# A change to a kernel

A Trainium2 kernel in Tile. Each change is traced through the code before it is run; then its result is given, and at the end why.

## The inputs

From the reference program:

~~~python
D_MODEL = 2048
BATCH = 1
SEQ = 256
DEPTH = 1
DEC_BATCH = 8
DEC_SEQ = 8
PAST_LEN = 256
PAGE_SIZE = 128
N_MEM = 256
FOX_HEADS = 8
FOX_HEAD_DIM = 128
FOX_WIDTH = FOX_HEADS * FOX_HEAD_DIM
Q_BLOCK = 128
SSD_HEADS = 16
SSD_HEAD_DIM = 64
SSD_WIDTH = SSD_HEADS * SSD_HEAD_DIM
SSD_GROUPS = 2
SSD_HEADS_PER_GROUP = SSD_HEADS // SSD_GROUPS
SSD_STATE = 128
SSD_CHUNK = 128
CONV_WIDTH = 4
CONV_DIM = SSD_WIDTH + 2 * SSD_GROUPS * SSD_STATE
MIX_WIDTH = FOX_WIDTH + SSD_WIDTH
XATTN_HEADS = 4
XATTN_HEAD_DIM = 128
XATTN_WIDTH = XATTN_HEADS * XATTN_HEAD_DIM
D_FF = 5632
FFN_RESIDUAL = 0.5
EPS = 1e-6
IN_SPLITS = (FOX_WIDTH, 2 * FOX_WIDTH, 3 * FOX_WIDTH, 3 * FOX_WIDTH + FOX_HEADS,
             3 * FOX_WIDTH + FOX_HEADS + SSD_WIDTH,
             3 * FOX_WIDTH + FOX_HEADS + SSD_WIDTH + CONV_DIM)
IN_PROJ_WIDTH = IN_SPLITS[-1] + SSD_HEADS
kernel_name = "fox_ssd_parallel_heads_macaron_decode_step"
~~~

The reference program's inputs, by name, type and shape:

~~~text
x_prompt: float32 [1, 256, 2048]
x_sample: float32 [8, 8, 2048]
cache_fox_k: float32 [1, 20, 128, 8, 128]
cache_fox_v: float32 [1, 20, 128, 8, 128]
cache_fox_logf: float32 [1, 20, 128, 8]
cache_mem_k: float32 [1, 8, 256, 4, 128]
cache_mem_v: float32 [1, 8, 256, 4, 128]
state_ssm: float32 [1, 8, 16, 64, 128]
state_conv: float32 [1, 8, 3, 1536]
page_table: int32 [8, 2]
mem_prompt: float32 [1, 256, 2048]
ffn1_norm: float32 [1, 2048]
ffn1_w_gate: float32 [1, 2048, 5632]
ffn1_w_up: float32 [1, 2048, 5632]
ffn1_w_down: float32 [1, 5632, 2048]
mix_norm: float32 [1, 2048]
w_in: float32 [1, 2048, 5656]
fox_b_f: float32 [1, 8]
fox_q_norm: float32 [1, 128]
fox_k_norm: float32 [1, 128]
conv_w: float32 [1, 4, 1536]
conv_b: float32 [1, 1536]
ssd_dt_bias: float32 [1, 16]
ssd_A_log: float32 [1, 16]
ssd_D: float32 [1, 16]
ssd_out_norm: float32 [1, 1024]
w_out: float32 [1, 2048, 2048]
xattn_norm: float32 [1, 2048]
mem_norm: float32 [1, 2048]
xattn_w_q: float32 [1, 2048, 512]
xattn_w_kv: float32 [1, 2048, 1024]
xattn_q_norm: float32 [1, 128]
xattn_k_norm: float32 [1, 128]
xattn_w_o: float32 [1, 512, 2048]
ffn2_norm: float32 [1, 2048]
ffn2_w_gate: float32 [1, 2048, 5632]
ffn2_w_up: float32 [1, 2048, 5632]
ffn2_w_down: float32 [1, 5632, 2048]
~~~

## The kernel

This version passes the check below. Parts that the changes do not touch are left out, as marked.

~~~python
from contextlib import ExitStack
import numpy as np
import concourse.bass as bass
from concourse import mybir
F32 = mybir.dt.float32
F32R = mybir.dt.float32r
I32 = mybir.dt.int32
AF = mybir.ActivationFunctionType
ALU = mybir.AluOpType
AX = mybir.AxisListType
PSUM = bass.MemoryType.PSUM
P = 128
D = 2048
KD = D // P
TP = 256
TS = 64
T = TP + TS
DFF = 5632
NF = DFF // P
FC = 4
# ... lines 21 to 24 left out
NH = 16
# ... lines 26 to 29 left out
V_G1, V_GM, V_GX, V_GE, V_G2 = 0, 16, 32, 48, 64
# ... lines 31 to 33 left out
NV = 162
C_ID, C_ONE, C_ID2, C_EPS, C_SGN, C_LOW, C_S2 = 0, 128, 256, 320, 321, 322, 323
NC0 = 351
C_MSK, C_MT, C_ES, C_M8, C_TM, C_BM, C_BB = 0, 256, 576, 1088, 1096, 1104, 1112
NC1 = 1144
def constants():
    i = np.arange(P)
    c0 = np.zeros((P, NC0), np.float32)
# ... lines 42 to 53 left out
    c1 = np.zeros((P, NC1), np.float32)
# ... lines 55 to 66 left out
    sc = np.ones(T)
    sc[[0]] = 0.0
    c2 = np.zeros((48, T), np.float32)
    c2[:8] = sc
    sc = np.ones(T)
# ... lines 72 to 78 left out
class Layer:
    def __init__(self, ctx, tc, I, O):
        self.tc, self.nc, self.I, self.O = tc, tc.nc, I, O
        self.ctx = ctx
        self.slot, self.due, self.queue, self.at, self.regs = 0, {}, [], 0, {}
    def pool(self, name, bufs=1, side=None):
# ... lines 85 to 89 left out
    def spawn(self, g, after=1):
        self.due.setdefault(self.slot + after, []).append(g)
# ... lines 92 to 102 left out
    def load(self, dram):
        w = self.g.tile([P, 1024], F32, tag="wr", name="wr", bufs=WR_BUFS)
        self.nc.sync.dma_start(out=w, in_=dram)
        return w
    def unit(self, dram, parts=1):
        g = self.g
        with self.tc.high_priority(offset=AHEAD):
            w = self.load(dram)
            h = g.tile([P, 1024], F32R, tag="wh", name="wh", bufs=WH_BUFS)
            l = g.tile([P, 1024], F32R, tag="wl", name="wl", bufs=WH_BUFS)
            n = 1024 // parts
            for i in range(parts):
                c = slice(i * n, (i + 1) * n)
                self.split(h[:, c], l[:, c], w[:, c])
        return h, l
    def mm3(self, out, wh, wl, xh, xl, first, last):
        mm = self.nc.tensor.matmul
# ... lines 120 to 139 stand in the diff
        if not isinstance(xh, list):
            xh, xl = [xh[:, k, :] for k in ks], [xl[:, k, :] for k in ks]
        i = 0
        for dram in units:
            h, l = self.unit(dram, parts)
            for u in range(8):
                k = ks[i]
                self.mm3(ps[:, :n], h[:, u * P:(u + 1) * P], l[:, u * P:(u + 1) * P], xh[k], xl[k],
                         i == 0, i == len(ks) - 1)
                i += 1
            self.tick()
# ... lines 151 to 157 stand in the diff
            self.split(t[:, :, 0, :], t[:, :, 1, :], w[:, i * 512:(i + 1) * 512].rearrange("p (k c) -> p k c", c=64))
            for u in range(8):
                k = 8 * i + u
                for x in (xh, xl):
                    nc.tensor.matmul(out=ps[:, :T], lhsT=t[:, u].rearrange("p a c -> p (a c)"), rhs=x[:, k, :],
                                     start=k == 0 and x is xh, stop=k == KD - 1 and x is xl)
        self.tick()
        return ps
    def small(self, cols=512, name="sm"):
# ... lines 167 to 181 stand in the diff
            nc.scalar.activation(out=acc, in_=x, func=AF.Square)
        else:
            s = (pool or self.g).tile([P, T], F32, tag="sq", name="sq", bufs=bufs)
            nc.scalar.activation(out=s[:, :n], in_=x, func=AF.Square)
            (eng or nc.gpsimd).tensor_tensor(out=acc, in0=acc, in1=s[:, :n], op=ALU.add)
    def rstd(self, acc, count, tag="r", n=T, pool=None, after=1):
        r = (pool or self.g).tile([P, T], F32, tag=tag, name=tag, bufs=1)
        self.spawn(self.rstd_steps(r, acc, count, n), after)
        return r
    def rstd_steps(self, r, acc, count, n):
        nc = self.nc
        ps = self.small(name="ssq")
        accs = acc if isinstance(acc, list) else [acc]
        for i, a in enumerate(accs):
            nc.tensor.matmul(out=ps[:, :n], lhsT=self.ones, rhs=a, start=i == 0, stop=i == len(accs) - 1)
        nc.scalar.activation(out=r[:, :n], in_=ps[:, :n], func=AF.Sqrt, bias=self.eps, scale=1.0 / count)
        nc.vector.reciprocal(out=r[:, :n], in_=r[:, :n])
        yield 0
    def new_x(self, pool=None):
        g = self.g
        self.xh = (pool or g).tile([P, KD, T], F32R, tag="xa", name="xh")
        self.xl = g.tile([P, KD, T], F32R, tag="xb", name="xl")
        self.acc = g.tile([P, T], F32, tag="acc", name="acc", bufs=2)
    def feed(self, m, x, gain):
        self.split(self.xh[:, m, :], self.xl[:, m, :], x, self.vec[:, gain + m:gain + m + 1])
# ... lines 207 to 213 stand in the diff
                for mp in range(8):
                    h, l = self.unit(wd[c, mp])
                    for m2 in range(2):
                        m = 2 * mp + m2
                        ps = self.small()
                        for k in range(FC):
                            o = (m2 * FC + k) * P
                            self.mm3(ps[:, :T], h[:, o:o + P], l[:, o:o + P], hh[:, k, :], hl[:, k, :], k == 0,
                                     k == FC - 1)
                        nc.vector.scalar_tensor_tensor(out=x[:, m, :], in0=ps[:, :T], scalar=0.5, in1=x[:, m, :],
                                                       op0=ALU.mult, op1=ALU.add)
# ... lines 225 to 227 left out
            for c in range(NCH):
                hh = fp.tile([P, FC, T], F32R, tag="hh", name="hh")
                hl = fp.tile([P, FC, T], F32R, tag="hl", name="hl")
                for j in range(FC):
                    m = c * FC + j
                    def up(parts=1):
                        return self.dense([wgu[1][m, 0], wgu[1][m, 1]], xh, xl, range(KD), T, parts)
                    def gated(pg):
                        a = fp.tile([P, T], F32, tag="a", name="a")
                        nc.vector.tensor_tensor(out=a, in0=pg[:, :T], in1=r, op=ALU.mult)
                        nc.scalar.activation(out=a, in_=a, func=AF.Silu)
                        return a
                    def both(a, pu, j):
                        u = fp.tile([P, T], F32, tag="u", name="u")
                        nc.vector.tensor_tensor(out=u, in0=pu[:, :T], in1=r, op=ALU.mult)
# ... lines 243 to 253 stand in the diff
                    down(*prev)
                prev = (c, hh, hl)
            down(*prev)
    def gates_in(self, ps, r):
        u = self.h.tile([P, T], F32, tag="v", name="u", bufs=2)[:48]
        self.nc.scalar.copy(out=u, in_=ps[64:112, :T])
# ... lines 260 to 266 stand in the diff
        tb = m.tile([P, 2], F32, tag="tb", name="tb")
        nc.vector.tensor_tensor(out=tb[:R, 0:1], in0=vec[:R, V_BIAS:V_BIAS + 1], in1=sgn[:R], op=ALU.mult)
        nc.scalar.activation(out=tb[32:48, 1:2], in_=vec[32:48, V_AL:V_AL + 1], func=AF.Exp)
        nc.vector.tensor_scalar(out=u, in0=u, scalar1=sgn[:R], scalar2=tb[:R, 0:1], op0=ALU.mult, op1=ALU.add)
        e = m.tile([P, T], F32, tag="qk", name="e", bufs=4)[:R]
        nc.vector.scalar_tensor_tensor(out=e, in0=u, scalar=-1.0, in1=u, op0=ALU.mult, op1=ALU.max)
        nc.scalar.activation(out=e, in_=e, func=AF.Exp, scale=-1.0)
        yield 2
        s = m.tile([P, T], F32, tag="qk", name="s", bufs=4)[:R]
        nc.vector.tensor_scalar(out=s, in0=e, scalar1=2.0, scalar2=None, op0=ALU.add)
        nc.vector.reciprocal(out=s, in_=s)
        nc.vector.tensor_tensor(out=s, in0=s, in1=e, op=ALU.mult)
        yield 2
        s2 = m.tile([P, T], F32, tag="qk", name="s2", bufs=4)[:R]
# ... lines 281 to 283 left out
        for n in (15, 13, 11, 9, 7, 5, 3):
            nc.vector.scalar_tensor_tensor(out=q, in0=q, scalar=1.0 / n, in1=s2, op0=ALU.add, op1=ALU.mult)
            if n in (13, 7):
                yield 2
        nc.vector.scalar_tensor_tensor(out=q, in0=q, scalar=1.0, in1=s, op0=ALU.add, op1=ALU.mult)
        nc.vector.tensor_scalar(out=u, in0=u, scalar1=0.0, scalar2=None, op0=ALU.max)
        nc.vector.scalar_tensor_tensor(out=u, in0=q, scalar=2.0, in1=u, op0=ALU.mult, op1=ALU.add)
        yield 2
        m = self.m
        st = self.st
        lg = self.h.tile([P, T], F32, tag="qk", name="lg", bufs=4)
# ... lines 295 to 299 left out
        nc.vector.tensor_scalar(out=lg[32:48], in0=u[32:48], scalar1=tb[32:48, 1:2], scalar2=-1.0, op0=ALU.mult,
                                op1=ALU.mult)
        c2 = self.h.tile([P, T], F32, tag="v", name="c2", bufs=2)
# ... lines 303 to 312 stand in the diff
                                 bias=st[32:48, o + P - 1:o + P])
        av = st[32:48, TP:T].rearrange("p (b t) -> p b t", t=8)
        d = m.tile([P, B, 8], F32, tag="dts", name="dts")
        nc.vector.tensor_tensor(out=d[32:48], in0=av[:, :, 7:8].to_broadcast([16, B, 8]), in1=av, op=ALU.subtract)
        nc.scalar.activation(out=st[96:112, TP:T], in_=d[32:48].rearrange("p b t -> p (b t)"), func=AF.Exp)
        el = m.tile([P, 9], F32, tag="el", name="el")
        nc.scalar.activation(out=el[32:48, 0:1], in_=st[32:48, 255:256], func=AF.Exp)
        nc.scalar.activation(out=el[32:48, 1:9], in_=av[:, :, 7], func=AF.Exp)
        cd = m.tile([P, 9, 16], F32, tag="cdr", name="cdr")
        nc.vector.tensor_tensor(out=cd[32:48], in0=self.ident[32:48, 32:48].unsqueeze(1).to_broadcast([16, 9, 16]),
                                in1=el[32:48].unsqueeze(2).to_broadcast([16, 9, 16]), op=ALU.mult)
        yield 2
        pt = self.small(name="ptg")
        nt = self.nt
        for k in range(3):
            n = P if k < 2 else TS
            nc.tensor.transpose(pt[:n, k * 112:(k + 1) * 112], st[0:112, k * P:k * P + n], self.ident[0:112, 0:112])
# ... lines 330 to 334 left out
        for rows in (slice(0, TS), slice(TS, P)):
            nc.scalar.activation(out=self.es[rows], in_=nt[0:TS, 2, 32:48], func=AF.Exp)
        pc = self.small(name="pcd")
# ... lines 338 to 340 left out
        nc.vector.tensor_tensor_scan(out=self.cp[0:64], data0=self.ones[0:64, 0:1].to_broadcast([64, 264]),
                                     data1=self.lfp[0:64], initial=0.0, op0=ALU.mult, op1=ALU.add)
        yield 2
        pc = self.small(name="pct")
        es = self.c1[0:64, C_ES:C_ES + 512]
# ... lines 346 to 349 left out
        nc.vector.tensor_tensor(out=t, in0=pc[:, 0:32].rearrange("p (a t) -> p a t", t=8),
                                in1=self.c1[:, C_TM:C_TM + 8].unsqueeze(1).to_broadcast([P, 4, 8]), op=ALU.mult)
        nc.vector.tensor_reduce(out=self.ct, in_=t, axis=AX.X, op=ALU.add)
    def conv(self, j, ps, r):
        nc, s, vec = self.nc, self.s, self.vec
# ... lines 355 to 366 left out
        w = [vec[:, V_CW + 4 * j + i:V_CW + 4 * j + i + 1] for i in range(4)]
        cb = vec[:, V_CB + j:V_CB + j + 1]
        nc.scalar.activation(out=ap, in_=pr[:, 0:256], func=AF.Identity, scale=w[0], bias=cb)
        nc.scalar.activation(out=as_, in_=sm[:, :, 0:8], func=AF.Identity, scale=w[0], bias=cb)
        for i in range(1, 4):
            nc.vector.scalar_tensor_tensor(out=ap, in0=pr[:, i:i + 256], scalar=w[i], in1=ap, op0=ALU.mult,
                                           op1=ALU.add)
            nc.vector.scalar_tensor_tensor(out=as_, in0=sm[:, :, i:i + 8], scalar=w[i], in1=as_, op0=ALU.mult,
# ... lines 375 to 380 stand in the diff
        nc, s = self.nc, self.s
        self.bn = s.tile([P, 2, 256], F32, tag="bn", name="bn")
        self.bs = bs = s.tile([P, 2, 256], F32R, tag="bs", name="bs")
        for k, (o, n) in enumerate(self.blocks()):
            pt = self.small(name="ptb")
            for gr in range(2):
                nc.tensor.transpose(pt[:n, gr * P:(gr + 1) * P], self.bc[:, gr, o:o + n], self.ident)
            if k < 2:
                nc.scalar.copy(out=self.bn[:, k, :], in_=pt[:, 0:256])
            else:
                for hf in range(2):
                    own = slice(32 * hf, 32 * hf + 32)
                    for q in (hf, 1 - hf):
                        nc.scalar.copy(out=bs[32 * q:32 * q + 32, hf, :], in_=pt[own, 0:256])
                    for q in (2, 3):
                        nc.vector.tensor_tensor(out=bs[32 * q:32 * q + 32, hf, :], in0=pt[own, 0:256],
                                                in1=bs[own, hf, :].bitcast(F32), op=ALU.subtract)
        self.cb = s.tile([P, 2, T], F32, tag="cb", name="cb")
        self.cm, self.yo = [], []
        for gr in range(2):
            cm = s.tile([P, B, TS], F32, tag="cm", name="cm", bufs=2)
            nc.gpsimd.memset(cm, 0.0)
            self.cm.append(cm)
            dg = cm.rearrange("p b t -> p (b t)")
            dst = bass.AP(dg.tensor, dg.offset, [list(dg.ap[0]), [TS + 8, B], [1, 8]])
            nc.gpsimd.tensor_copy(out=dst, in_=self.bc[:, 2 + gr, TP:T].rearrange("p (b t) -> p b t", t=8))
        yield 1
        for gr in range(2):
            pt = self.small(name="pcb")
            for o, n in self.blocks():
                nc.tensor.matmul(out=pt[:n, o:o + n], lhsT=self.bc[:, gr, o:o + n], rhs=self.bc[:, 2 + gr, o:o + n],
# ... lines 412 to 417 stand in the diff
        for k, (o, n) in enumerate(self.blocks()):
            pt = self.small(name="ptx")
            for j in range(4):
                nc.tensor.transpose(pt[:n, j * P:(j + 1) * P], self.xs[:, 4 * gr + j, o:o + n], self.ident)
            nc.vector.tensor_tensor(
                out=xdt[:n, k, :].rearrange("p (h q) -> p h q", q=64),
                in0=pt[:n].rearrange("p (h q) -> p h q", q=64),
                in1=self.nt[:n, k, 64 + 8 * gr:72 + 8 * gr].unsqueeze(2).to_broadcast([n, 8, 64]), op=ALU.mult)
        xe = []
        for k, n in ((2, TS), (0, P), (1, P)):
            t = s.tile([P, 512], F32, tag="xde", name="xde", bufs=2)
            xe.append(t)
            nc.gpsimd.tensor_tensor(
                out=t[:n].rearrange("p (h q) -> p h q", q=64),
                in0=xdt[:n, k, :].rearrange("p (h q) -> p h q", q=64),
                in1=self.nt[:n, k, 96 + 8 * gr:104 + 8 * gr].unsqueeze(2).to_broadcast([n, 8, 64]), op=ALU.mult)
            if k == 2:
                self.xx = xx = s.tile([P, 2, 512], F32R, tag="xx", name="xx")
                for hf in range(2):
                    own, other = slice(32 * hf, 32 * hf + 32), slice(32 - 32 * hf, 64 - 32 * hf)
                    nc.scalar.copy(out=xx[own, hf, :], in_=t[own])
                    nc.vector.tensor_tensor(out=xx[other, hf, :], in0=t[own], in1=xx[own, hf, :].bitcast(F32),
                                            op=ALU.subtract)
                nc.scalar.copy(out=xx[TS:P], in_=xx[0:TS].bitcast(F32))
        yield 2
        sl = slice(gr * 512, (gr + 1) * 512)
        self.hs = hs = s.tile([P, 512], F32, tag="hs", name="hs")
        ps = self.small(name="pst")
        nc.tensor.matmul(out=ps, lhsT=self.bn[:, 0, gr * P:(gr + 1) * P], rhs=xe[1], start=True, stop=True)
        nc.scalar.copy(out=hs, in_=ps)
        h1 = s.tile([P, 512], F32, tag="xde", name="h1", bufs=2)
        nc.gpsimd.tensor_tensor(out=h1.rearrange("p (h q) -> p h q", q=64), in0=hs.rearrange("p (h q) -> p h q", q=64),
                                in1=self.cd[:, 0, 8 * gr:8 * gr + 8].unsqueeze(2).to_broadcast([P, 8, 64]),
                                op=ALU.mult)
        yield 1
        ps = self.small(name="pst")
        nc.tensor.matmul(out=ps, lhsT=self.bn[:, 1, gr * P:(gr + 1) * P], rhs=xe[2], start=True, stop=True)
        nc.vector.tensor_tensor(out=h1, in0=h1, in1=ps, op=ALU.add)
        nc.sync.dma_start(out=self.O["p_ssm"][:, sl], in_=h1)
    def sample_read(self, gr, b0):
# ... lines 458 to 460 left out
        for b in bs:
            ss.append(s.tile([P, 512], F32, tag="ss", name="ss", bufs=5))
            nc.sync.dma_start(out=ss[-1], in_=self.I["sst"][b, gr])
        yield 2
        if b0 == 0:
            self.pyo = self.long("pyo")
        for n, b in enumerate(bs):
            nc.tensor.matmul(out=self.pyo[64 * n:64 * n + 64], lhsT=self.cm[gr][:, b, :], rhs=ss[n], start=b0 == 0,
                             stop=b0 == B - 2)
        gs = slice(gr * P, (gr + 1) * P)
        bb = []
        for n, b in enumerate(bs):
            mask = self.c1[:, C_BM + b:C_BM + b + 1]
            bb.append(s.tile([P, P], F32R, tag="bh", name="bh", bufs=2))
# ... lines 475 to 477 left out
            nc.gpsimd.tensor_tensor(
                out=sv, in0=sv, in1=self.cd[:, 1 + b, 8 * gr:8 * gr + 8].unsqueeze(2).to_broadcast([P, 8, 64]),
                op=ALU.mult)
        yield 1
        for n, b in enumerate(bs):
            ps = self.small(name="pss")
            nc.tensor.matmul(out=ps, lhsT=bb[n], rhs=self.xx[:, b // 4, :], start=True, stop=True)
            nc.vector.tensor_tensor(out=ss[n], in0=ss[n], in1=ps, op=ALU.add)
            nc.sync.dma_start(out=self.O["s_ssm"][b, gr], in_=ss[n])
            if n == 0:
                yield 1
        if b0 == B - 2:
            yo = s.tile([P, 512], F32, tag="cm", name="yo", bufs=2)
            self.yo.append(yo)
# ... lines 492 to 512 stand in the diff
        for w in ws:
            nc.gpsimd.tensor_tensor(out=w[:, 0:TP], in0=w[:, 0:TP], in1=self.cb[:, gr, 0:TP], op=ALU.mult)
            nc.gpsimd.tensor_tensor(out=w[:TS, TP:T], in0=w[:TS, TP:T], in1=self.cb[:TS, gr, TP:T], op=ALU.mult)
        po = self.small(name="po")
        j4 = j % 4
        nc.tensor.matmul(out=po[:, 0:P], lhsT=self.hs[:, j4 * P:(j4 + 1) * P], rhs=self.bc[:, 2 + gr, P:TP], start=True,
                         stop=True)
        nc.vector.tensor_tensor(out=e, in0=po[:, 0:P], in1=e, op=ALU.mult)
        yield 1
        py = self.small(name="py")
        cs = [slice(64 * (2 * j4 + hh), 64 * (2 * j4 + hh) + 64) for hh in range(2)]
        for k, (o, n) in enumerate(self.blocks()):
            for hh, w in enumerate(ws):
                nc.tensor.matmul(out=py[64 * hh:64 * hh + 64, o:o + n], lhsT=self.xdt[:n, k, cs[hh]],
                                 rhs=w[:n, o:o + n], start=True, stop=k < 2)
        for hh in range(2):
            nc.tensor.matmul(out=py[64 * hh:64 * hh + 64, TP:T], lhsT=self.yo[gr][:, cs[hh]],
                             rhs=self.c0[:, C_ID2:C_ID2 + 64], start=False, stop=True)
        y = self.xs[:, j, :]
        nc.vector.scalar_tensor_tensor(out=y, in0=y, scalar=self.vec[:, V_D + j:V_D + j + 1], in1=py[:, :T],
                                       op0=ALU.mult, op1=ALU.add)
        nc.gpsimd.tensor_tensor(out=y[:, P:TP], in0=y[:, P:TP], in1=e, op=ALU.add)
    def gate(self, j, ps, r, between=None):
# ... lines 536 to 543 left out
    def head_norms(self, vs, gains, outs, spare, n=T):
# ... lines 545 to 549 left out
        for i, s in enumerate(sq):
# ... lines 551 to 554 left out
        nc.scalar.activation(out=rr[:, :n], in_=pss[:, :n], func=AF.Sqrt, bias=self.eps, scale=1.0 / 128)
# ... lines 556 to 558 left out
        nc.vector.scalar_tensor_tensor(out=rs[:, :n], in0=rh[:, :n].bitcast(F32), scalar=self.c0[:, C_LOW:C_LOW + 1],
                                       in1=rr[:, :n], op0=ALU.mult, op1=ALU.add)
        yield 1
        for i, (v, gn, o) in enumerate(zip(vs, gains, outs)):
            pb = self.small(name="pbn")
            nc.tensor.matmul(out=pb[:, :n], lhsT=self.sel[:, 24 + i:25 + i].to_broadcast([P, P]), rhs=rs[:, :n],
                             start=True, stop=True)
            nc.vector.scalar_tensor_tensor(out=o, in0=v, scalar=gn, in1=pb[:, :n], op0=ALU.mult, op1=ALU.mult)
    def softmax_rows(self, pool, x, n, tag):
        nc = self.nc
        mx = pool.tile([P, 4], F32, tag=tag + "mx", name=tag + "mx", bufs=2)
        for i, (src, dst) in enumerate(x):
            nc.vector.tensor_reduce(out=mx[:, i:i + 1], in_=src, axis=AX.X, op=ALU.max, negate=True)
        for i, (src, dst) in enumerate(x):
            nc.scalar.activation(out=dst, in_=src, func=AF.Exp, bias=mx[:, i:i + 1], accum_out=mx[:, 2 + i:3 + i])
        nc.vector.reciprocal(out=mx[:, 2:2 + len(x)], in_=mx[:, 2:2 + len(x)])
        for i, (src, dst) in enumerate(x):
            nc.vector.tensor_scalar(out=dst, in0=dst, scalar1=mx[:, 2 + i:3 + i], scalar2=None, op0=ALU.mult)
    def fox_heads(self, hs, qk, vv):
        gk = self.vec[:, V_FK:V_FK + 1]
        yield from self.head_norms(qk, (self.gq, gk, self.gq, gk), qk,
# ... lines 580 to 588 stand in the diff
        pv = self.small(name="pvt")
        for i, (o, n) in enumerate(self.blocks()):
            nc.tensor.transpose(pv[:n, i * P:(i + 1) * P], v[:, o:o + n], self.ident)
        vn = m.tile([P, TP], F32, tag="vn", name="vn", bufs=2)
# ... lines 593 to 608 stand in the diff
        pt = self.small(name="ppt")
        for i in range(3):
            nc.tensor.transpose(pt[:, i * P:(i + 1) * P], l[:, i * P:(i + 1) * P], self.ident)
        p = m.tile([P, 384], F32, tag="pt", name="pt", bufs=1)
        nc.scalar.copy(out=p, in_=pt[:, 0:384])
        yield 1
        po = self.small(name="pof")
        nc.tensor.matmul(out=po[:, 0:TP], lhsT=vn[:, 0:P], rhs=p[:, 0:TP], start=True, stop=False)
        nc.tensor.matmul(out=po[:, P:TP], lhsT=vn[:, P:TP], rhs=p[:, TP:384], start=False, stop=True)
        self.split(self.fh[:, h, 0:TP], self.fl[:, h, 0:TP], po[:, 0:TP])
    def fox_past(self):
# ... lines 620 to 622 left out
        nc.gpsimd.dma_start(out=ix[0:64], in_=bass.AP(pt.tensor, pt.offset, [[2, 8], [0, 8], [1, 2]]))
        fx = m.tile([P, 2], F32, tag="fx", name="fx")
        nc.vector.tensor_copy(out=fx[0:64], in_=ix[0:64])
        nc.vector.tensor_scalar(out=fx[0:64], in0=fx[0:64], scalar1=8.0, scalar2=self.rowh[0:64], op0=ALU.mult,
                                op1=ALU.add)
        for j in range(2):
            iu = m.tile([P, 1], mybir.dt.uint32, tag="iu%d" % j, name="iu")
            nc.vector.tensor_copy(out=iu[0:64], in_=fx[0:64, j:j + 1])
            nc.gpsimd.indirect_dma_start(out=self.lfp[0:64, j * P:(j + 1) * P], out_offset=None, in_=self.I["clf"],
                                         in_offset=bass.IndirectOffsetOnAxis(ap=iu[0:64, 0:1], axis=0))
# ... lines 633 to 637 left out
    def fox_unit(self, u):
# ... lines 639 to 670 left out
        sc = self.long("scs")
# ... lines 672 to 692 left out
        pt = self.small(name="pts")
# ... lines 694 to 696 left out
        for j in range(2):
            dg = ptm[:, j].rearrange("p h c -> p (h c)")
            dst = bass.AP(dg.tensor, dg.offset, [list(dg.ap[0]), [128, 4], [40, 4], [1, 8]])
            nc.vector.tensor_copy(out=dst, in_=pt[:, j * P:(j + 1) * P].rearrange("p (b h t) -> p b h t", b=4, t=8))
        dg = pnm[0:64].rearrange("p h c -> p (h c)")
        dst = bass.AP(dg.tensor, dg.offset, [list(dg.ap[0]), [32, 4], [136, 4], [1, 8]])
        nc.vector.tensor_copy(out=dst, in_=pt[0:64, 256:384].rearrange("p (b h t) -> p b h t", b=4, t=8))
        yield 2
# ... lines 705 to 714 left out
        nc.scalar.copy(out=os_, in_=po[:, 0:P])
        yield 1
        pt2 = self.small(name="pt2")
        nc.tensor.transpose(pt2[:, 0:P], os_, self.ident)
        o = TP + 8 * b0
        for b in range(4):
            src = pt2[:, 32 * b:32 * b + 32].rearrange("p (h t) -> p h t", t=8)
            self.split(self.fh[:, hs, o + 8 * b:o + 8 * b + 8], self.fl[:, hs, o + 8 * b:o + 8 * b + 8], src)
# ... lines 723 to 729 stand in the diff
            nc.scalar.dma_start(out=self.c1, in_=I["c1"])
            self.gq = m.tile([P, 1], F32, tag="gq", name="gq")
            nc.vector.tensor_scalar(out=self.gq, in0=vec[:, V_FQ:V_FQ + 1], scalar1=SCALE, scalar2=None, op0=ALU.mult)
# ... lines 733 to 739 left out
            self.fl = m.tile([P, H, T], F32R, tag="fl", name="fl")
            self.qs = m.tile([P, H, TS], F32, tag="qs", name="qs")
            self.ks = m.tile([P, H, TS], F32, tag="ks", name="ks")
# ... lines 743 to 749 stand in the diff
            self.cd = m.tile([P, 9, 16], F32, tag="cdb", name="cdb")
            self.ct = m.tile([P, 4], F32, tag="ct", name="ct")
# ... lines 752 to 758 stand in the diff
            def heads(pr):
                qk, vv = [], []
                for h in (2 * pr, 2 * pr + 1):
                    for n in range(3):
                        p = proj(12 + 3 * h + n)
                        t = hp.tile([P, T], F32, tag="qk" if n < 2 else "v", name="qkv", bufs=4 if n < 2 else 2)
                        nc.vector.tensor_tensor(out=t, in0=p[:, :T], in1=r, op=ALU.mult)
                        (qk if n < 2 else vv).append(t)
                    nc.sync.dma_start(out=O["fox_v"][h], in_=t)
                self.spawn(self.fox_heads((2 * pr, 2 * pr + 1), qk, vv))
            with self.pool("h") as hp:
                self.h = hp
                with self.pool("s") as s:
                    self.s = s
                    self.bc = s.tile([P, 4, T], F32, tag="bc", name="bc")
# ... lines 774 to 780 stand in the diff
                            self.spawn(self.bc_prep(), 2)
                        if j == 3:
                            self.spawn(self.group(0), 2)
# ... lines 784 to 819 left out
                    last = self.g.tile([P, T], F32, tag="acc", name="acc", bufs=2)
# ... lines 821 to 859 left out
    def memory_rms(self, a):
        nc, acc = self.nc, self.macc
# ... lines 862 to 870 left out
    def x_sample(self, a, gi):
# ... lines 872 to 891 left out
        sc = self.long("xsc")
# ... lines 893 to 898 left out
        l = a.tile([P, NMEM], F32, tag="xl", name="xl", bufs=2)
# ... lines 900 to 919 left out
        nc.scalar.copy(out=os_, in_=po[:, 0:P])
# ... lines 921 to 924 left out
        for b4 in range(4):
            o = TP + (4 * gi + b4) * 8
            self.split(self.ah[:, :, o:o + 8], self.al[:, :, o:o + 8], src[:, b4])
    def x_scores(self, a, h):
        nc = self.nc
        sc = self.small(name="xps")
        for i in range(2):
            nc.tensor.matmul(out=sc[:, i * NMEM:(i + 1) * NMEM], lhsT=self.xq[:, h, i * P:(i + 1) * P],
                             rhs=self.km[:, h, :], start=True, stop=True)
        l = a.tile([P, 512], F32, tag="xpl", name="xpl", bufs=2)
        self.softmax_rows(a, [(sc[:, i * NMEM:(i + 1) * NMEM], l[:, i * NMEM:(i + 1) * NMEM]) for i in range(2)], 2, "xp")
        yield 2
        pt = self.small(name="xpp")
# ... lines 938 to 942 left out
        nc.scalar.copy(out=p.rearrange("p j t -> p (j t)"), in_=pt)
        self.pp[h] = p
    def x_values(self, h, p):
        nc = self.nc
        po = self.small(name="xpv")
        for j in range(2):
            nc.tensor.matmul(out=po[:, 0:TP], lhsT=self.vm[:, j, h * P:(h + 1) * P], rhs=p[:, j, :], start=j == 0,
                             stop=j == 1)
        self.split(self.ah[:, h, 0:TP], self.al[:, h, 0:TP], po[:, 0:TP])
# ... lines 952 to 958 stand in the diff
            gk = vec[:, V_XK:V_XK + 1]
            self.xq = xq = a.tile([P, XH, T], F32, tag="xq", name="xq")
            self.km = km = a.tile([P, XH, NMEM], F32, tag="km", name="km")
# ... lines 962 to 968 left out
            for _ in self.memory_rms(a):
                pass
            for h in range(XH):
                ps = self.dense([I["wq"][h, 0], I["wq"][h, 1]], xh, xl, range(KD))
# ... lines 973 to 976 left out
            self.spawn(self.head_norms(xqs, [gq] * XH, xqs, spare))
            self.spawn(self.x_sample(a, 0), 1)
            self.spawn(self.x_sample(a, 1), 6)
            for h in range(XH):
                ps = self.dense([I["wk"][h, 0], I["wk"][h, 1]], self.mh, self.ml, range(KD), NMEM)
                nc.vector.tensor_tensor(out=km[:, h, :], in0=ps[:, :NMEM], in1=self.mr[:, :NMEM], op=ALU.mult)
            self.spawn(self.head_norms(kms, [gk] * XH, kms, spare, NMEM))
            self.pp = {}
            for h in range(XH):
                self.spawn(self.x_scores(a, h), 3 + h)
            ps = [self.ps.tile([P, 512], F32, tag="mm", name="mmv", bufs=2) for _ in range(2)]
            for u in range(8):
                wh, wl = self.unit(I["wv"][u])
                for k2 in range(2):
                    k = 2 * u + k2
                    sl = slice(k2 * 512, (k2 + 1) * 512)
                    for i in range(2):
                        ts = slice(i * P, (i + 1) * P)
                        mm = nc.tensor.matmul
# ... lines 996 to 1009 left out
            for mp in range(8):
                wh, wl = self.unit(I["wx"][mp])
                for m2 in range(2):
                    m = 2 * mp + m2
                    ps = self.small()
                    for k in range(XH):
                        o = (m2 * XH + k) * P
                        self.mm3(ps[:, :T], wh[:, o:o + P], wl[:, o:o + P], self.ah[:, k, :], self.al[:, k, :], k == 0,
                                 k == XH - 1)
                    nc.vector.tensor_tensor(out=x[:, m, :], in0=x[:, m, :], in1=ps[:, :T], op=ALU.add)
                    self.feed(m, x[:, m, :], V_G2)
    def run(self):
        tc, nc, I, O = self.tc, self.nc, self.I, self.O
        ctx = self.ctx
        self.g = g = ctx.enter_context(self.pool("g"))
        self.ps = ctx.enter_context(tc.tile_pool(name="ps", bufs=1, space=PSUM))
        self.c0 = c0 = g.tile([P, NC0], F32, tag="c0", name="c0")
        self.vec = g.tile([P, NV], F32, tag="vec", name="vec")
        self.ident = c0[:, C_ID:C_ID + P]
        self.ones = c0[:, C_ONE:C_ONE + P]
        self.eps = c0[:, C_EPS:C_EPS + 1]
        self.sgn = c0[:, C_SGN:C_SGN + 1]
        x1 = nc.dram_tensor("x1_scratch", (KD, P, T), F32, kind="Internal").ap()
        self.new_x()
        with self.pool("x1") as xpool:
            x = xpool.tile([P, KD, T], F32, tag="x", name="x")
# ... lines 1036 to 1067 stand in the diff
        x = self.x
        self.cross()
        self.mpc.__exit__(None, None, None)
        def out(m):
# ... lines 1072 to 1077 left out
WR_BUFS, WH_BUFS = 3, 3
# ... lines 1079 to 1086 left out
def prepare(x_prompt, x_sample, cache_fox_k, cache_fox_v, cache_fox_logf, cache_mem_k, cache_mem_v, state_ssm,
# ... lines 1088 to 1092 left out
    I = {}
    xx = np.concatenate([x_prompt[0], x_sample.reshape(TS, D)])
    I["x"] = c(xx.T.reshape(KD, P, T).transpose(1, 0, 2))
    vec = np.zeros((P, NV), np.float32)
# ... lines 1097 to 1163 left out
    I = {n: nc.dram_tensor(n + "_in", a.shape, mybir.dt.from_np(a.dtype), kind="ExternalInput").ap()
         for n, a in arrays.items()}
# ... lines 1166 to 1170 left out
~~~

## The check

Each version is built for the chip and then run in the instruction-level simulator with its race detector on. The run must end, and the outputs must be finite and agree with the reference within bounds. A version can fail by a data race, a semaphore race, a deadlock, NaN or inf, wrong values, a read of memory that it has not written, or a refusal by the build. The simulator fills memory that was never written with NaN and refuses most reads of bytes that still belong to an earlier tile. Tile gives a tile its slot at its first write; tiles of one tag take their slots in the order in which the code first writes them, while other ready work may be reordered; a deadlock over slots is found when the kernel is built.

## Change 1, to the kernel above

~~~diff
--- before.py
+++ after.py
@@ -120,20 +120,33 @@
         mm(out=out, lhsT=wh, rhs=xh, start=first, stop=False)
         mm(out=out, lhsT=wh, rhs=xl, start=False, stop=False)
         mm(out=out, lhsT=wl, rhs=xh, start=False, stop=last)
-    def first(self, ws, xh, xl, prepare):
-        nc, g = self.nc, self.g
-        ps = self.small(name="first")
-        for i, w in enumerate(ws):
-            h = g.tile([P, 1024], F32R, tag="wh", name="wh", bufs=WH_BUFS)
-            l = g.tile([P, 1024], F32R, tag="wl", name="wl", bufs=WH_BUFS)
+    def first(self, wg, wu, pool, prepare):
+        g, xh, xl = self.g, self.xh, self.xl
+        self.keep = self.tc.keep_in_program_order
+        ps = [self.small(name="first") for _ in range(2)]
+        for i in range(2):
+            parts = []
+            for w, p, t in ((wg[i], g, ("wh", "wl")), (wu[i], pool, ("uh%d" % i, "ul%d" % i))):
+                n = WH_BUFS if p is g else 1
+                parts.append([p.tile([P, 1024], F32R, tag=t[a], name=t[a][:2], bufs=n) for a in range(2)] + [w])
             for u in range(8):
-                k, c = 8 * i + u, slice(u * P, (u + 2) * P)
+                k, c, o = 8 * i + u, slice(u * P, (u + 2) * P), slice(u * P, (u + 1) * P)
                 prepare(k)
                 if u % 2 == 0:
-                    self.split(h[:, c], l[:, c], w[:, c])
-                self.mm3(ps[:, :T], h[:, u * P:(u + 1) * P], l[:, u * P:(u + 1) * P], xh[:, k, :], xl[:, k, :],
-                         k == 0, k == KD - 1)
+                    for h, l, w in parts:
+                        self.split(h[:, c], l[:, c], w[:, c], keep=self.keep)
+                for n in range(3):
+                    for p, (h, l, w) in zip(ps, parts):
+                        self.keep(self.nc.tensor.matmul(
+                            out=p[:, :T], lhsT=(h, l, h)[n][:, o], rhs=(xh, xh, xl)[n][:, k, :],
+                            start=k == 0 and n == 0, stop=k == KD - 1 and n == 2))
         return ps
+    def warm(self, pool):
+        z = pool.tile([P, 512], F32, tag="wz", name="wz", bufs=1)
+        self.nc.vector.memset(z, 0.0)
+        ps = self.small(name="warm")
+        for _ in range(2):
+            self.nc.tensor.matmul(out=ps, lhsT=z[:, 0:P], rhs=z, start=True, stop=True)
     def dense(self, units, xh, xl, ks, n=T, parts=1, ps=None):
         if ps is None:
             ps = self.ps.tile([P, 512], F32, tag="mm", name="mm", bufs=2)
@@ -151,7 +164,7 @@
         return ps
     def narrow(self, dram, xh, xl):
         nc, g = self.nc, self.g
-        ps = self.ps.tile([P, 512], F32, tag="mm", name="mm", bufs=2)
+        ps = self.small(name="nar")
         w = self.load(dram)
         for i in range(2):
             t = g.tile([P, 8, 2, 64], F32R, tag=("wh", "wl")[i], name="wn", bufs=WH_BUFS)
@@ -167,15 +180,15 @@
         return self.ps.tile([P, cols], F32, tag="sm", name=name, bufs=4)
     def long(self, name):
         return self.ps.tile([P, 512], F32, tag="acc", name=name, bufs=2)
-    def split(self, h, l, x, gain=None):
+    def split(self, h, l, x, gain=None, keep=lambda ins: ins):
         nc = self.nc
         if gain is None:
-            nc.scalar.copy(out=h, in_=x)
-            nc.vector.tensor_tensor(out=l, in0=x, in1=h.bitcast(F32), op=ALU.subtract)
+            self.cast = keep(nc.scalar.copy(out=h, in_=x))
+            keep(nc.vector.tensor_tensor(out=l, in0=x, in1=h.bitcast(F32), op=ALU.subtract))
         else:
-            nc.scalar.activation(out=h, in_=x, func=AF.Identity, scale=gain)
-            nc.vector.scalar_tensor_tensor(out=l, in0=x, scalar=gain, in1=h.bitcast(F32), op0=ALU.mult,
-                                           op1=ALU.subtract)
+            self.cast = keep(nc.scalar.activation(out=h, in_=x, func=AF.Identity, scale=gain))
+            keep(nc.vector.scalar_tensor_tensor(out=l, in0=x, scalar=gain, in1=h.bitcast(F32), op0=ALU.mult,
+                                                op1=ALU.subtract))
     def square_into(self, acc, x, first, n=T, eng=None, pool=None, bufs=2):
         nc = self.nc
         if first:
@@ -207,7 +220,7 @@
         self.square_into(self.acc, x, m == 0)
     def ffn(self, x, wgu, wd, finish, pg0=None):
         nc = self.nc
-        r = self.rstd(self.acc, D, after=1 if pg0 is None else 2)
+        r = self.rstd(self.acc, D, after=2 if pg0 is None else 4)
         xh, xl = self.xh, self.xl
         with self.pool("ffn", 2) as fp:
             def down(c, hh, hl):
@@ -243,11 +256,16 @@
                         nc.vector.tensor_tensor(out=u, in0=u, in1=a, op=ALU.mult)
                         self.split(hh[:, j, :], hl[:, j, :], u)
                     if m == 0 and pg0 is not None:
-                        pu0 = up(4)
                         continue
-                    pg = self.dense([wgu[0][m, 0], wgu[0][m, 1]], xh, xl, range(KD))
-                    if m == 1 and pg0 is not None:
-                        both(gated(pg0), pu0, 0)
+                    early = m == (0 if pg0 is None else 1)
+                    pg = self.dense([wgu[0][m, 0], wgu[0][m, 1]], xh, xl, range(KD),
+                                    ps=self.small(name="first") if early else None)
+                    if early:
+                        pu = up()
+                        if pg0 is not None:
+                            both(gated(pg0[0]), pg0[1], 0)
+                        both(gated(pg), pu, j)
+                        continue
                     a = gated(pg)
                     both(a, up(), j)
                 if prev is not None:
@@ -260,7 +278,9 @@
         self.nc.vector.tensor_tensor(out=u, in0=ps[:48, :T], in1=u, op=ALU.add)
         self.nc.vector.tensor_tensor(out=u, in0=u, in1=r[:48], op=ALU.mult)
         return u
-    def gates(self, u):
+    def gates(self, ps, r):
+        u = self.gates_in(ps, r)
+        yield 2
         nc, m = self.nc, self.h
         vec, sgn = self.vec, self.sgn
         R = 48
@@ -303,10 +323,9 @@
         nc.scalar.dma_start(out=c2[0:48], in_=self.I["c2"])
         nc.vector.tensor_tensor_scan(out=st[0:48], data0=c2[0:48], data1=lg[0:48], initial=0.0, op0=ALU.mult,
                                      op1=ALU.add)
+        nc.sync.dma_start(out=self.sums, in_=st[0:48])
         nc.vector.tensor_copy(out=st[64:80], in_=u[32:48])
         yield 2
-        nc.scalar.copy(out=self.hl[0:48], in_=st[0:48])
-        nc.vector.tensor_tensor(out=self.hl[64:112], in0=st[0:48], in1=self.hl[0:48].bitcast(F32), op=ALU.subtract)
         for c in range(2):
             o = c * P
             nc.scalar.activation(out=st[96:112, o:o + P], in_=st[32:48, o:o + P], func=AF.Exp, scale=-1.0,
@@ -375,6 +394,8 @@
                                            op1=ALU.add)
         dst = self.xs[:, j, :] if j < 8 else self.bc[:, j - 8, :]
         nc.scalar.activation(out=dst, in_=a, func=AF.Silu)
+    def spread(self, out, row, n):
+        self.nc.sync.dma_start(out=out, in_=bass.AP(self.sums.tensor, self.sums.offset + row * T, [[0, P], [1, n]]))
     def blocks(self):
         return ((0, P), (P, P), (TP, TS))
     def bc_prep(self):
@@ -412,6 +433,7 @@
                                  start=True, stop=True)
             nc.scalar.copy(out=self.cb[:, gr, 0:TP], in_=pt[:, 0:TP])
             nc.scalar.copy(out=self.cb[0:TS, gr, TP:T], in_=pt[0:TS, TP:T])
+        self.ws = self.spread_heads(0)
     def group(self, gr):
         nc, s = self.nc, self.s
         self.xdt = xdt = s.tile([P, 3, 512], F32, tag="xdt", name="xdt")
@@ -492,21 +514,22 @@
             nc.vector.tensor_tensor(
                 out=yo.rearrange("p (h q) -> p h q", q=64), in0=self.pyo.rearrange("p (h q) -> p h q", q=64),
                 in1=self.es[:, 8 * gr:8 * gr + 8].unsqueeze(2).to_broadcast([P, 8, 64]), op=ALU.mult)
+    def spread_heads(self, j):
+        ws = []
+        for h in range(2 * j, min(2 * j + 2, NH)):
+            ws.append(self.s.tile([P, T], F32, tag="w", name="w", bufs=4))
+            self.spread(ws[-1], 32 + h, T)
+        return ws
     def ssd_heads(self, j):
         nc, s = self.nc, self.s
         gr = j // 4
         e = s.tile([P, P], F32, tag="ebc", name="ebc", bufs=2)
-        ws = []
-        for hh in range(2):
+        ws, self.ws = self.ws, self.spread_heads(j + 1)
+        for hh, w in enumerate(ws):
             h = 2 * j + hh
-            pa = self.small(name="pa")
-            nc.tensor.matmul(out=pa[:, :T], lhsT=self.sel[:, 8 + h:9 + h].to_broadcast([P, P]), rhs=self.hl,
-                             start=True, stop=True)
-            w = s.tile([P, T], F32, tag="w", name="w", bufs=4)
-            ws.append(w)
-            nc.vector.tensor_tensor(out=w, in0=pa[:, :T], in1=self.c1[:, C_MT:C_MT + T], op=ALU.add)
             rows = slice(64 * hh, 64 * hh + 64)
-            nc.scalar.activation(out=e[rows], in_=pa[rows, P:TP], func=AF.Exp)
+            nc.scalar.activation(out=e[rows], in_=w[rows, P:TP], func=AF.Exp)
+            nc.vector.tensor_tensor(out=w, in0=w, in1=self.c1[:, C_MT:C_MT + T], op=ALU.add)
             for k, (o, n) in enumerate(self.blocks()):
                 nc.scalar.activation(out=w[:n, o:o + n], in_=w[:n, o:o + n], func=AF.Exp, bias=self.na[:n, k, h:h + 1])
         yield 1
@@ -580,9 +603,15 @@
                                    lambda: self.h.tile([P, 384], F32, tag="l", name="sql", bufs=2))
         yield 1
         for n, h in enumerate(hs):
-            self.spawn(self.fox_prompt(h, qk[2 * n], qk[2 * n + 1], vv[n]), 1 + 2 * n)
-    def fox_prompt(self, h, q, k, v):
+            l = self.h.tile([P, 384], F32, tag="l", name="l", bufs=2)
+            self.spread(l[:, 0:P], h, P)
+            self.spread(l[:, P:384], h, TP)
+            self.spawn(self.fox_prompt(h, qk[2 * n], qk[2 * n + 1], vv[n], l), 2 + 2 * n)
+    def fox_prompt(self, h, q, k, v, l):
         nc, m = self.nc, self.h
+        msk = self.c1[:, C_MSK:C_MSK + 256]
+        for i, sl in enumerate((slice(0, P), slice(P, 384))):
+            nc.vector.tensor_tensor(out=l[:, sl], in0=msk[:, P - i * P:256], in1=l[:, sl], op=ALU.subtract)
         nc.sync.dma_start(out=self.O["fox_k"][h], in_=k)
         nc.gpsimd.tensor_copy(out=self.qs[:, h, :], in_=q[:, TP:T])
         nc.gpsimd.tensor_copy(out=self.ks[:, h, :], in_=k[:, TP:T])
@@ -593,16 +622,11 @@
         nc.scalar.copy(out=vn, in_=pv[:, 0:TP])
         nc.scalar.copy(out=self.vs[:TS, h, :], in_=pv[:TS, TP:TP + P])
         sc = self.small(name="sc")
-        neg = self.sel[:, h:h + 1].to_broadcast([P, P])
-        nc.tensor.matmul(out=sc[:, 0:P], lhsT=q[:, 0:P], rhs=k[:, 0:P], start=True, stop=False)
-        nc.tensor.matmul(out=sc[:, 0:P], lhsT=neg, rhs=self.hl[:, 0:P], start=False, stop=True)
-        nc.tensor.matmul(out=sc[:, P:384], lhsT=q[:, P:TP], rhs=k[:, 0:TP], start=True, stop=False)
-        nc.tensor.matmul(out=sc[:, P:384], lhsT=neg, rhs=self.hl[:, 0:TP], start=False, stop=True)
-        l = m.tile([P, 384], F32, tag="l", name="l", bufs=2)
-        msk = self.c1[:, C_MSK:C_MSK + 256]
+        nc.tensor.matmul(out=sc[:, 0:P], lhsT=q[:, 0:P], rhs=k[:, 0:P], start=True, stop=True)
+        nc.tensor.matmul(out=sc[:, P:384], lhsT=q[:, P:TP], rhs=k[:, 0:TP], start=True, stop=True)
         for i, sl in enumerate((slice(0, P), slice(P, 384))):
             nc.vector.scalar_tensor_tensor(out=l[:, sl], in0=sc[:, sl], scalar=self.nt[:, i, h:h + 1],
-                                           in1=msk[:, P - i * P:256], op0=ALU.add, op1=ALU.add)
+                                           in1=l[:, sl], op0=ALU.add, op1=ALU.add)
         yield 1
         self.softmax_rows(m, [(l[:, 0:P], l[:, 0:P]), (l[:, P:384], l[:, P:384])], 2, "fx")
         yield 1
@@ -723,7 +747,7 @@
     def mixer(self, x1):
         nc, I, O, vec = self.nc, self.I, self.O, self.vec
         xh, xl = self.xh, self.xl
-        r = self.rstd(self.acc, D)
+        r = self.rstd(self.acc, D, after=2)
         with self.pool("m") as m:
             self.m = m
             self.c1 = m.tile([P, NC1], F32, tag="c1", name="c1")
@@ -743,7 +767,7 @@
             self.vs = m.tile([P, H, P], F32, tag="vs", name="vs")
             self.acy = m.tile([P, T], F32, tag="acy", name="acy")
             self.st = m.tile([P, T], F32, tag="st", name="st")
-            self.hl = m.tile([P, T], F32R, tag="hl", name="hl")
+            self.sums = nc.dram_tensor("sums_scratch", (48, T), F32, kind="Internal").ap()
             self.nt = m.tile([P, 3, 112], F32, tag="nt", name="nt")
             self.na = m.tile([P, 3, 16], F32, tag="na", name="na")
             self.es = m.tile([P, 16], F32, tag="es", name="es")
@@ -752,7 +776,6 @@
             self.lfp = m.tile([P, 264], F32, tag="lfp", name="lfp")
             self.cp = m.tile([P, 264], F32, tag="cp", name="cp")
             nc.gpsimd.memset(self.st, 0.0)
-            nc.gpsimd.tensor_copy(out=self.hl, in_=self.st)
             self.fox_past()
             def proj(i):
                 return self.dense([I["win"][i, 0], I["win"][i, 1]], xh, xl, range(KD))
@@ -774,7 +797,7 @@
                     self.spx = s.tile([P, 12, B, 3], F32, tag="spx", name="spx")
                     nc.scalar.dma_start(out=self.spx, in_=I["scv"])
                     self.cvo = s.tile([P, 12, 9, 3], F32, tag="cvo", name="cvo")
-                    self.spawn(self.gates(self.gates_in(self.narrow(I["wfd"], xh, xl), r)), 3)
+                    self.spawn(self.gates(self.narrow(I["wfd"], xh, xl), r), 2)
                     for i, j in enumerate((8, 9, 10, 11, 0, 1, 2, 3, 4, 5, 6, 7)):
                         self.conv(j, proj(i), r)
                         if j == 11:
@@ -952,7 +975,7 @@
     def cross(self):
         nc, I, O, vec, x = self.nc, self.I, self.O, self.vec, self.x
         xh, xl = self.xh, self.xl
-        r = self.rstd(self.acc, D)
+        r = self.rstd(self.acc, D, after=2)
         with self.pool("xa") as a:
             gq = a.tile([P, 1], F32, tag="xgq", name="xgq")
             nc.vector.tensor_scalar(out=gq, in0=vec[:, V_XQ:V_XQ + 1], scalar1=SCALE, scalar2=None, op0=ALU.mult)
@@ -1036,32 +1059,45 @@
             warm = g.tile([P, T], F32, tag="sq", name="warm", bufs=2)
             nc.gpsimd.memset(warm[:, 0:1], 0.0)
             nc.scalar.activation(out=warm[:, 0:1], in_=warm[:, 0:1], func=AF.Identity)
-            nc.sync.dma_start(out=x[:, 0:1, :], in_=I["x"][:, 0:1, :])
+            self.warm(xpool)
+            wg = [g.tile([P, 1024], F32, tag="wr", name="wr", bufs=WR_BUFS) for _ in range(2)]
+            wu = [xpool.tile([P, 1024], F32, tag="ur%d" % i, name="ur") for i in range(2)]
+            def take(k0, k1):
+                nc.sync.dma_start(out=x[:, k0:k1, :], in_=I["x"][:, k0:k1, :])
+            head, tail = slice(0, 2 * P), slice(2 * P, 1024)
+            take(0, 1)
             nc.scalar.dma_start(out=self.vec, in_=I["vec"])
-            ws = [self.load(I["f1g"][0, 0])]
-            nc.sync.dma_start(out=x[:, 1:4, :], in_=I["x"][:, 1:4, :])
-            nc.sync.dma_start(out=x[:, 4:8, :], in_=I["x"][:, 4:8, :])
-            ws.append(self.load(I["f1g"][0, 1]))
-            nc.sync.dma_start(out=x[:, 8:12, :], in_=I["x"][:, 8:12, :])
-            nc.sync.dma_start(out=x[:, 12:16, :], in_=I["x"][:, 12:16, :])
-            nc.scalar.dma_start(out=c0, in_=I["c0"])
+            nc.sync.dma_start(out=wg[0][:, head], in_=I["f1g"][0, 0][:, head])
+            nc.scalar.dma_start(out=wu[0][:, head], in_=I["f1u"][0, 0][:, head])
+            take(1, 3)
+            nc.sync.dma_start(out=wg[0][:, tail], in_=I["f1g"][0, 0][:, tail])
+            nc.sync.dma_start(out=wu[0][:, tail], in_=I["f1u"][0, 0][:, tail])
+            take(3, 6)
+            take(6, 9)
+            nc.sync.dma_start(out=wg[1], in_=I["f1g"][0, 1])
+            nc.sync.dma_start(out=wu[1], in_=I["f1u"][0, 1])
+            take(9, 12)
+            take(12, 16)
+            nc.sync.dma_start(out=c0, in_=I["c0"])
             self.sel = g.tile([P, 28], F32R, tag="sel", name="sel")
-            nc.vector.tensor_copy(out=self.sel, in_=c0[:, C_S2:C_S2 + 28])
             self.rs = g.tile([P, T], F32R, tag="rs", name="rs")
             def finish(m):
                 nc.scalar.dma_start(out=x1[m], in_=x[:, m, :])
                 if m == 0:
                     self.new_x()
                 self.feed(m, x[:, m, :], V_GM)
-            pg = self.first(ws, self.xh, self.xl, lambda k: self.split(
-                self.xh[:, k, :], self.xl[:, k, :], x[:, k, :], self.vec[:, V_G1 + k:V_G1 + k + 1]))
+            pg = self.first(wg, wu, xpool, lambda k: self.split(
+                self.xh[:, k, :], self.xl[:, k, :], x[:, k, :], self.vec[:, V_G1 + k:V_G1 + k + 1], self.keep))
+            nc.vector.tensor_copy(out=self.sel, in_=c0[:, C_S2:C_S2 + 28])
             accs = [self.acc, g.tile([P, T], F32, tag="acc", name="acc", bufs=2)]
             def squares(k0, k1):
-                for k in range(k0, k1):
-                    self.square_into(accs[k % 2], x[:, k, :], k < 2, T, (nc.gpsimd, nc.vector)[k % 2], xpool, 6)
+                with tc.issue_after(self.cast.ins):
+                    for k in range(k0, k1):
+                        self.square_into(accs[k % 2], x[:, k, :], k < 2, T, (nc.gpsimd, nc.vector)[k % 2], xpool, 6)
                 yield 0
-            self.spawn(squares(0, 8), 1)
-            self.spawn(squares(8, KD), 2)
+            self.spawn(squares(0, 6), 1)
+            self.spawn(squares(6, 11), 2)
+            self.spawn(squares(11, KD), 3)
             self.acc = accs
             self.ffn(x, (I["f1g"], I["f1u"]), I["f1d"], finish, pg)
         self.mixer(x1)
~~~

### Trace

1. The hunks, in order.
 - `first`: fills gate and up together into two `sm` PSUM tiles, with new tags `uh0..ul1`; `warm` is added.
 - `narrow`: its PSUM moves from tag `mm` to `sm`.
 - `split`: gains `keep` and records `self.cast`.
 - `ffn`: `rstd` delays become 2 and 4; the first pairs are reordered.
 - `gates`: takes `ps, r`, with a `yield 2` in front; `sums` DMA write is added and `self.hl` writes are removed.
 - `spread`: DMA broadcast of one row of `sums`.
 - `bc_prep`: ends with `self.ws = self.spread_heads(0)`.
 - `ssd_heads`: takes `self.ws` and prefetches `j + 1`; tag `w`, 4 slots.
 - `fox_heads`/`fox_prompt`: tag `l` is filled by `spread`, mask minus row.
 - `mixer`: `sums` DRAM replaces `hl`; `gates` is spawned after 2; `rstd` after 2.
 - `cross`: `rstd` after 2.
 - `run`: split loads, `warm`, `squares` in three parts.

2. `first`: at u=0, c is columns 0:256, which is `head`. At u=2 c is 256:512, inside `tail`; at u=6 it is 768:1024. For i=1 whole tiles are loaded. k runs 0 to 15; start falls at k=0, n=0 and stop at k=15, n=2. The products are h·xh, l·xh, h·xl, the same three as `mm3`. The two accumulators are separate tiles, hence separate banks, so one `start` does not clear the other's bits. All operands are written before their read.

3. `warm`: z is memset over 128×512 and the output is one 512-column fp32 bank, legal for TensorE. The tile is never read, and releases after the second matmul.

4. Can `sm`, with 4 slots, block in `ffn`? Order of first writes: warm, pg0[0], pg0[1], pg, then ssq. Three are held; ssq takes the slot that warm released, and Sqrt frees it without needing the held ones. pu uses `mm`. This closes.

5. Is r of the first `ffn` written before `gated`? `squares` fall at slots 1, 2, 3 and `rstd` at 4. pg's `dense` ticks twice and `up()` twice, so slot 4 is reached before `both(gated(pg0[0]), ...)`. In the second `ffn`, `rstd` after 2 falls in pg's two ticks. In `cross`, the first `dense` also supplies two. In `mixer`, `narrow` ticks once and the first `proj` twice, before `conv` reads r; `gates` reads it at slot 3, later than 2. All close.

6. `squares` starts at the first tick, after `first` has set `self.cast`, so `issue_after` has an instruction to name. `sel` is copied from c0 after its DMA is traced.

7. Values: `sums` rows 0:48 are st rows 0:48. Fox uses row h with `msk - row`, replacing the negative selector; slices are 128 and 256 wide on both sides. SSD uses row 32+h, where the scan left the decay sums. The Exp into `e` is traced before the mask is added in place, so `e` gets the unmasked row as before.

8. `ssd_heads`: at j=0 it takes heads 0, 1 and prefetches 2, 3; at j=3, 8 and 9; at j=7 `range(16, 16)` is empty. Two pairs of `w` fit four slots.

9. `sums` is new DRAM: who writes it before the first read? The only printed writer is `nc.sync.dma_start(out=self.sums, in_=st[0:48])` in `gates`. The first reader is `spread_heads(0)` in `bc_prep`. Tile derives dependencies from the order in which code is traced, so the positions must be counted. `tick` is left out; `spawn` files a generator under `self.slot + after`, and a yielded number is taken as the same delay.

10. Counting from slot s at the start of `narrow`. `narrow` ticks once, to s+1; `gates` is due s+3. The `gates` steps: gates_in at s+3; u and e at s+5; s at s+7; s2 and the series at s+9; after n=13, s+11; after n=7, s+13; after the last `yield 2`, s+15, where the scan and the `sums` DMA stand. Then s+17 for the exponentials and s+19 for the transposes into `nt`.

11. `bc_prep`: j=11 is i=3, after four `proj` of two ticks, so slot s+9. It is spawned with 2, due s+11. It has one `yield 1`, so the second part, ending in `spread_heads(0)`, is traced at s+12. That is three slots before s+15.

12. Is the slot model sound? `group(0)` is spawned after i=7, slot s+17, due s+19, and reads `self.nt`; `gates` filed itself for s+19 during tick s+17, before that spawn, so it runs first. The model agrees with that consumer's need. The old code read `hl` only in `ssd_heads`, much later; the new read sits earlier than the write.

13. Could a dependency still order it? The read is traced first, so tracking gives write-after-read: the `sums` write waits for the read. No line fills `sums` beforehand; it is an `Internal` tensor. The two `w` tiles for heads 0 and 1 therefore load unwritten DRAM, which the simulator fills with NaN. `ssd_heads(0)` puts them through Exp, then the multiply by `cb`, the matmul into `py` and `y`.

14. Later rows: the `spread_heads(j + 1)` calls and the `fox_heads` reads come from later places, so the fault concerns heads 0 and 1. These two still feed the mixer output.

15. Forecast: the early prefetch in `bc_prep` reads `sums` before its only writer is traced, on every schedule if the yields are slot counts. The bytes are the NaN fill, carried by a legal, ordered DMA into arithmetic, so NaN on the way is the likely first sign; a direct report of the unwritten read is the alternative. The left-out `tick` is the remaining doubt.

Verdict before the run: it produces NaN or inf (chance of passing: 21 in 100).

### Result

The version produced NaN or inf.

~~~text
NonfiniteError: sums_scratch has 40960 nan elements, 100%
~~~

## Trying a fix

Steps 11 and 13 found it. The 40960 NaN elements of `sums_scratch` are 128 × 320, one `[P, T]` tile `w` filled by `spread_heads(0)`; a fox read has at most 128 × 256. The 100% fits a read traced before the `sums` write.

~~~diff
--- before.py
+++ after.py
@@ -325,4 +325,5 @@
                                      op1=ALU.add)
         nc.sync.dma_start(out=self.sums, in_=st[0:48])
+        self.ws = self.spread_heads(0)
         nc.vector.tensor_copy(out=st[64:80], in_=u[32:48])
         yield 2
@@ -434,5 +435,4 @@
             nc.scalar.copy(out=self.cb[:, gr, 0:TP], in_=pt[:, 0:TP])
             nc.scalar.copy(out=self.cb[0:TS, gr, TP:T], in_=pt[0:TS, TP:T])
-        self.ws = self.spread_heads(0)
     def group(self, gr):
         nc, s = self.nc, self.s
~~~

The first prefetch now follows the only `sums` write in the same step of `gates`, so Tile makes it wait for that write, whatever the slots. `self.s` is already set, and the count of `w` tiles is unchanged. `ssd_heads(0)` needs `na`, likely filled later in `gates`, so `self.ws` should exist by then. The risk is a later fault that the stopped run hid, in the fox row reads. Chance of passing: 80 in 100.

The patched version passed the check.

The pass confirms that the first read of `sums` has to be traced after its write; the patched version was not run on a chip. It cures the fault and keeps the row loads and prefetch; only the first load starts later. The two hunks were not tested apart. Calling `spread_heads(0)` at the head of `ssd_heads(0)` would likely do too. That `na` is filled later in `gates` was a guess at left-out lines.

## Why change 1 failed

The rule that decides the case is Tile's tracking: it takes dependencies from the order in which the code is traced, so a read traced before a write makes the write wait for the read. Before the change these sums lay in `self.hl`, read in `ssd_heads` and `fox_prompt`, and `bc_prep` did not read them.

A chip would be harmed too, not run: the load precedes the write there as well, so heads 0 and 1 would use whatever the scratch held.

The trace in hindsight. The forecast was right. Steps 9 to 11 and 13 decided it, and they hold.

One sentence of step 12 is false: the old code read `hl` not only in `ssd_heads` but also in `fox_prompt`, in the two matmuls with `lhsT=neg` that the diff removes. The forecast does not rest on it.

Steps 10 to 12 rested on the left-out `tick` and on unseen lines inside `gates`; the failure and the pass of the patched version support the order, not each slot number. Step 14 put the `fox_heads` reads later without a count; the patched version leaves them unchanged and passes. The path through Exp in step 13 was not reached, because the check stopped at the DMA read.

To carry over. When a change moves the write or the read of a buffer, on chip or in DRAM, find which of the two is traced first; where generators are spawned and yielded by slots, count the slots of both, and their order within a slot. A read traced first is ordered before the write.
